# A change to a kernel

A Trainium2 kernel in raw Bass. Each change is traced through the code before it is run; then its result is given, and at the end why.

## The inputs

From the reference program:

~~~python
D_MODEL = 1024
BATCH = 1
SEQ = 512
DEPTH = 2
HEAD_DIM = 64
NSA_HEADS = 8
NSA_KV_GROUPS = 1
NSA_HPG = NSA_HEADS // NSA_KV_GROUPS
SB_HEADS = 4
SB_HEAD_DIM = 128
ROPE_THETA = 500000.0
ROT_DIM = HEAD_DIM // 4
CMP_BLOCK = 32
CMP_STRIDE = 16
CMP_HIDDEN = 256
SEL_BLOCK = 64
SEL_TOP_N = 8
WINDOW = 512
Q_BLOCK = 128
D_FF = 4 * D_MODEL
RMS_EPS = 1e-6
NSA_W = NSA_HEADS * HEAD_DIM
KV_W = NSA_KV_GROUPS * HEAD_DIM
SB_W = SB_HEADS * SB_HEAD_DIM
IN_W = NSA_W + 6 * KV_W + 3 * NSA_HEADS + 3 * SB_W + 2 * D_MODEL
GRID_W = 64
CTX_LEN = 256
N_MIXERS = 2
D_FF_2 = 4 * D_MODEL
N_MOD = 6
NORM_EPS = 1e-6
MLA_HEADS = 8
MLA_NOPE = 128
MLA_ROPE = 64
MLA_V = 128
MLA_Q_RANK = 384
MLA_KV_RANK = 256
ROPE_BASE = 10000.0
GLA_HEADS = 4
GLA_DK = D_MODEL // 2 // GLA_HEADS
GLA_DV = D_MODEL // GLA_HEADS
GLA_GATE_RANK = 16
GLA_TAU = 16.0
GLA_CHUNK = 64
_drawn_inputs = setup_inputs
def setup_inputs(seed=0):
    out = dict(first_inputs(seed))
    for name, value in second_inputs(seed + 1).items():
        if name != "x":
            out[name + "_2"] = value
    return out
def setup_inputs(seed=0):
    import zlib
    import numpy as np
    out = dict(_drawn_inputs(seed))
    spreads = {}
    factors = {'ctx_2': 2.671,
     'norm_g_2': 5.792,
     'mla_g_q_2': 8.0,
     'mla_g_kv_2': 8.0,
     'gla_b_gate_2': 6.349,
     'gla_g_o_2': 8.0}
    for name, (base, spread) in spreads.items():
        noise = np.random.default_rng([zlib.crc32(name.encode()), seed]).standard_normal(out[name].shape)
        drawn = base * np.exp(spread * noise) if base else spread * noise
        out[name] = jnp.asarray(drawn.astype(out[name].dtype))
    for name, factor in factors.items():
        out[name] = (out[name] * factor).astype(out[name].dtype)
    return out
~~~

## The kernel

This version passes the check below. Parts that the changes do not touch are left out, as marked.

~~~python
from contextlib import ExitStack, contextmanager
import numpy as np
import concourse.bass as bass
from concourse import mybir
F32 = mybir.dt.float32
F32R = mybir.dt.float32r
I32 = mybir.dt.int32
U32 = mybir.dt.uint32
ALU = mybir.AluOpType
ACT = mybir.ActivationFunctionType
AX_X = mybir.AxisListType.X
P = 128
D = 1024
KT = D // P
# ... lines 15 to 32 left out
FF_GROUPS = 8
# ... lines 34 to 36 left out
U_ADA = 24
ADA_W = U_ADA * 256 // FF_GROUPS
ADA_C = ADA_W // P
# ... lines 40 to 103 left out
def split_lo(dve, k, n, width=UNIT, it=0, per=0):
    dve.wait_ge(k.w_hi, n + 1 + per * it)
    dve.tensor_tensor(k.wlo[:, slot(k, n), 0:width], k.raw[:, n % 2, 0:width],
                      k.whi[:, slot(k, n), 0:width].bitcast(F32), ALU.subtract).then_inc(k.w_lo, 1)
def unit_ready(pe, k, n, it=0, per=0):
# ... lines 109 to 114 left out
        last = pe.matmul(out, wlo, xhi, start=False, stop=stop)
# ... lines 116 to 127 left out
        last = mm3(pe, outs, whi, wlo, xs, i == 0, i == len(w_tiles) - 1)
# ... lines 129 to 138 left out
class Norm:
    NAMES = ("squared", "summed", "root", "column", "inverse", "spread", "gathered")
    def __init__(self, k, name, src, kt, tok, bank, it=0, sems=None, adds=None):
        self.k, self.src, self.kt, self.tok, self.bank, self.it = k, src, kt, tok, bank, it
# ... lines 143 to 146 left out
        self.squared, self.summed, self.root, self.column, self.inverse, self.spread, self.gathered = self.sems
        self.sums = self.rb = k.ps[:, bank * 512:bank * 512 + tok]
        self.stat, self.nst = k.ps[:, 3584:3584 + self.nt], k.nst
    def at(self, it):
        return Norm(self.k, self.name, self.src, self.kt, self.tok, self.bank, it, self.sems)
    def act_square(self, act, t):
        k, tok = self.k, self.tok
        if t >= 2:
            act.wait_ge(self.summed, t - 1 + self.kt * self.it)
# ... lines 156 to 159 left out
    def act_root(self, act):
        act.wait_ge(self.summed, self.adds * (self.it + 1))
        act.activation(self.k.root[:, 0:self.tok], self.sums[0:1, :], ACT.Sqrt,
                       bias=self.k.c["eps"][0:1, 0:1]).then_inc(self.root, 1)
    def act_root_columns(self, act):
        act.wait_ge(self.summed, self.adds * (self.it + 1))
        act.activation(self.k.root_cols[:, 0:self.nt], self.stat, ACT.Sqrt,
                       bias=self.k.c["eps"][:, 0:1]).then_inc(self.column, 1)
    def act_all(self, act, before=None):
# ... lines 169 to 175 left out
    def pe_add(self, pe, t):
# ... lines 177 to 181 left out
        last.then_inc(self.summed, 1)
# ... lines 183 to 198 left out
    def act_square_cols(self, act, i, t, c0, w):
        k = self.k
        if i >= 2:
            act.wait_ge(self.summed, i - 1)
        act.activation(k.sqt[:, i % 2, c0:c0 + w], self.src[:, t, c0:c0 + w], ACT.Square,
                       scale=float((self.kt * P) ** -0.5)).then_inc(self.squared, 1)
    def pe_add_cols(self, pe, i, t, c0, w):
        k = self.k
        pe.wait_ge(self.squared, i + 1)
        pe.matmul(self.sums[:, c0:c0 + w], k.c["ones"], k.sqt[:, i % 2, c0:c0 + w],
                  start=t == 0, stop=t == self.kt - 1).then_inc(self.summed, 1)
    def act_context_first(self, act, before=None):
# ... lines 211 to 229 left out
    def pe_column_sums(self, pe):
# ... lines 231 to 234 left out
        last.then_inc(self.summed, self.adds)
    def pe_all(self, pe, before=5):
# ... lines 237 to 266 left out
class Normed:
    def __init__(self, k, name, norm, hi, lo, parts):
        self.k, self.norm, self.hi, self.lo, self.parts = k, norm, hi, lo, parts
        self.scaled, self.hi_done, self.lo_done = [k.sem(f"{name}_{s}") for s in ("scaled", "hi_done", "lo_done")]
    def dve(self, dve):
# ... lines 272 to 274 left out
        def lo(t):
            dve.wait_ge(self.hi_done, np_ * (t + 1))
            for c0, w, scale, shift in self.parts:
                src = k.sqt[:, t % 2, c0:c0 + w]
                hi = self.hi[:, t, c0:c0 + w].bitcast(F32)
                dst = self.lo[:, t, c0:c0 + w]
                if shift is None:
                    dve.tensor_tensor(dst, src, hi, ALU.subtract).then_inc(self.lo_done, 1)
                else:
                    dve.scalar_tensor_tensor(dst, src, shift[:, t:t + 1], hi, ALU.add,
                                             ALU.subtract).then_inc(self.lo_done, 1)
        for t in range(kt):
            if t >= 2:
                dve.wait_ge(self.lo_done, np_ * (t - 1))
            for c0, w, scale, shift in self.parts:
                dve.scalar_tensor_tensor(k.sqt[:, t % 2, c0:c0 + w], n.src[:, t, c0:c0 + w],
                                         scale[:, t:t + 1], n.rb[:, c0:c0 + w], ALU.mult,
                                         ALU.mult).then_inc(self.scaled, 1)
# ... lines 293 to 295 left out
    def act(self, act):
        k, n = self.k, self.norm
        np_ = len(self.parts)
        for t in range(n.kt):
            act.wait_ge(self.scaled, np_ * (t + 1))
# ... lines 301 to 305 left out
class Residual:
    def __init__(self, k, name, norm, x, parts):
        self.k, self.norm, self.x, self.parts = k, norm, x, parts
        self.scaled, self.even, self.odd = [k.sem(f"{name}_{s}") for s in ("scaled", "even", "odd")]
    def add(self, e, t, sem):
        n = self.norm
        e.wait_ge(self.scaled, len(self.parts) * (t + 1))
        e.tensor_tensor(self.x[:, t, 0:n.tok], self.x[:, t, 0:n.tok], n.src[:, t, 0:n.tok], ALU.add).then_inc(sem, 1)
    def dve(self, dve):
        n = self.norm
        for t in range(n.kt):
            for c0, w, scale in self.parts:
                dve.scalar_tensor_tensor(n.src[:, t, c0:c0 + w], n.src[:, t, c0:c0 + w], scale[:, t:t + 1],
                                         n.rb[:, c0:c0 + w], ALU.mult, ALU.mult).then_inc(self.scaled, 1)
# ... lines 320 to 326 left out
class Seam:
# ... lines 328 to 428 left out
    def dve_scale(self, dve, p, t):
# ... lines 430 to 432 left out
        dve.scalar_tensor_tensor(self.y[:, t, c], self.y[:, t, c], self.parts[p][0][:, t:t + 1], self.rows_bank(p),
                                 ALU.mult, ALU.mult).then_inc(self.s["scaled"], 1)
    def add(self, e, p, t, sem):
        c = self.cols(p)
        e.wait_ge(self.s["scaled"], KT * p + t + 1)
# ... lines 438 to 451 left out
    def dve_h_lo(self, dve, p, t):
        c, shift = self.cols(p), self.parts[p][2]
        dve.wait_ge(self.s["h_hi"], KT * p + t + 1)
        src, hi, lo = self.buffer(t, c), self.k.hhi[:, t, c].bitcast(F32), self.k.hlo[:, t, c]
        if shift is None:
            dve.tensor_tensor(lo, src, hi, ALU.subtract).then_inc(self.s["h_lo"], 1)
        else:
            dve.scalar_tensor_tensor(lo, src, shift[:, t:t + 1], hi, ALU.add, ALU.subtract).then_inc(self.s["h_lo"], 1)
class ProjectHead:
# ... lines 461 to 519 left out
    def first_weights(self, u, i, m):
        k = self.k
        a = i * 256 + m * P
        hi, lo = self.early if u == 0 else (k.whi[:, slot(k, self.n0 + 5), :], k.wlo[:, slot(k, self.n0 + 5), :])
        return hi[:, a:a + P], lo[:, a:a + P]
    def act(self, act):
        k, n0, seam = self.k, self.n0, self.seam
        def take(p, j):
# ... lines 528 to 534 left out
            act.activation(dst, src, ACT.Copy).then_inc(self.taken, 1)
# ... lines 536 to 544 left out
        for j in range(4, KT):
            take(0, j)
            if j == 5:
                n = n0 + 4
                act.wait_ge(k.w_loaded[n % 2], 16 * (n // 2 + 1))
                act.activation(self.early[0], k.raw[:, n % 2, :], ACT.Copy).then_inc(k.w_hi, 1)
# ... lines 551 to 568 left out
    def dve(self, dve):
# ... lines 570 to 576 left out
        for j in range(4, KT):
            seam.dve_gather(dve, 0, j)
            if j == 5:
                n = n0 + 4
                dve.wait_ge(k.w_hi, n + 1)
                dve.tensor_tensor(self.early[1], k.raw[:, n % 2, :], self.early[0].bitcast(F32),
                                  ALU.subtract).then_inc(k.w_lo, 1)
# ... lines 584 to 795 left out
def stage_compress(nc, k, b):
# ... lines 797 to 803 left out
    with nc.Block() as block:
# ... lines 805 to 845 left out
        def _(act):
# ... lines 847 to 849 left out
            for br in range(2):
                act.activation(b.ks_hi[:, br, :], b.kr[:, br, :], ACT.Copy, scale=K_SCALE).then_inc(k_hi, 1)
            act.activation(b.vhi, b.v, ACT.Copy).then_inc(v_hi, 1)
            act.activation(b.identr, k.c["ident"], ACT.Copy)
            act.activation(b.causalr, k.c["causal"], ACT.Copy)
            gelu_row(0)
            for h in range(HEADS):
                own, _ = head_rows(h)
                act.activation(b.qs[own, h, :], b.qr[own, h // 2, :], ACT.Copy).then_inc(q_hi, 1)
            gelu_row(1)
            for c in range(2):
                act.wait_ge(turned, c + 1)
                src = k.ps[:, 1024 + 512 * c:1024 + 512 * c + 2 * NCP].rearrange("p (h c) -> p h c", c=NCP)
                act.activation(b.hid[:, c, :, 0:NC], src[:, :, 0:NC], ACT.Copy).then_inc(copied, 1)
            act.wait_ge(outs_ready, 1)
            act.activation(b.kc[:, 0:NC], k.ps[:, 2048:2048 + NC], ACT.Copy)
            act.wait_ge(outs_ready, 2)
            act.activation(b.vc[0:NC, :], k.ps[0:NC, 2560:2560 + 64], ACT.Copy)
def stage_cmp_attention(nc, k, b):
    scored, masked, expd, probs, flipped, chain = (
        k.sem(f"ca_{s}") for s in ("scored", "masked", "exp", "probs", "flipped", "chain"))
    with nc.Block() as block:
# ... lines 872 to 887 left out
        def _(dve):
# ... lines 889 to 895 left out
            def bias_max(half):
# ... lines 897 to 907 left out
                dve.tensor_tensor(s, s, top.unsqueeze(3).to_broadcast([P, 2, HEADS, NC]), ALU.subtract).then_inc(masked, 1)
# ... lines 909 to 926 left out
        def _(act):
            def copy(t):
                act.wait_ge(flipped, t + 1)
                for g in range(2):
                    a = t * 512 + 2048 * g
                    act.activation(b.pct[0:NC, 4 * g:4 * g + 4, t * P:(t + 1) * P],
                                   k.ps[0:NC, a:a + 512].rearrange("p (h q) -> p h q", q=P), ACT.Copy)
# ... lines 934 to 939 left out
def stage_causal_attention(nc, k, b):
    names = ("scored", "maxed", "expd", "inverted", "scaled", "flipped", "pt_hi", "pt_lo", "summed", "hi_done", "lo_done")
# ... lines 942 to 955 left out
    with nc.Block() as block:
        @block.tensor
        def _(pe):
# ... lines 959 to 968 left out
            def flips(i):
                u, h, br, t = at_step(i)
                pe.wait_ge(s["scaled"], i + 1)
# ... lines 972 to 977 left out
            def values(u, part):
                h, br, j = u // 2, u % 2, QT - 1 - part
                bank = VALUES + (h % 2) * 512
                if br == 0 and part == 0:
# ... lines 982 to 984 left out
                if part == 0:
                    pe.wait_ge(s["pt_lo"], QT * (u + 1))
                out = k.ps[0:64, bank + j * P:bank + 512]
                hi, lo = b.pt[u % 2]
                vhi, vlo = b.vhi[:, j, 64 * br:64 * br + 64], b.vlo[:, j, 64 * br:64 * br + 64]
                pe.matmul(out, vhi, hi[:, j, j * P:SEQ], start=False, stop=True, skip_group_check=True)
                pe.matmul(out, vlo, hi[:, j, j * P:SEQ], start=False, stop=True, skip_group_check=True)
                last = pe.matmul(out, vhi, lo[:, j, j * P:SEQ], start=False, stop=True,
                                 skip_group_check=True)
                if j == 0:
                    last.then_inc(s["summed"], 1)
# ... lines 996 to 1006 left out
        def _(dve):
# ... lines 1008 to 1015 left out
            def low(i):
                u, h, br, t = at_step(i)
                w = (t + 1) * P
                hi, lo = (x[:, 0:t + 1, t * P:w] for x in b.pt[u % 2])
                dve.wait_ge(s["pt_hi"], i + 1)
                dve.tensor_tensor(lo, flip_tile(i, w).rearrange("p (j q) -> p j q", q=P), hi.bitcast(F32),
                                  ALU.subtract).then_inc(s["pt_lo"], 1)
            def head_low(h):
                bank, rows = VALUES + (h % 2) * 512, slice(64 * (h % 2), 64 * (h % 2) + 64)
                dve.wait_ge(s["hi_done"], h + 1)
                dve.tensor_tensor(b.onlo[rows, h // 2, :], k.ps[0:64, bank:bank + 512], b.onhi[rows, h // 2, :].bitcast(F32),
                                  ALU.subtract).then_inc(s["lo_done"], 1)
# ... lines 1028 to 1041 left out
        def _(pool):
            for i in range(STEPS):
# ... lines 1044 to 1046 left out
                pool.tensor_scalar(p, p, stat(i, 2), b.gate[:, t, 3 * h + 1 + br:3 * h + 2 + br], ALU.mult,
                                   ALU.mult).then_inc(s["scaled"], 1)
        @block.scalar
        def _(act):
# ... lines 1051 to 1058 left out
            def high(i):
# ... lines 1060 to 1062 left out
                if u >= 2:
                    act.wait_ge(s["summed"], u - 1)
                act.activation(b.pt[u % 2][0][:, 0:t + 1, t * P:w], flip_tile(i, w).rearrange("p (j q) -> p j q", q=P),
                               ACT.Copy).then_inc(s["pt_hi"], 1)
            def head_high(h):
                bank, rows = VALUES + (h % 2) * 512, slice(64 * (h % 2), 64 * (h % 2) + 64)
                act.wait_ge(s["summed"], 2 * h + 2)
                act.activation(b.onhi[rows, h // 2, :], k.ps[0:64, bank:bank + 512], ACT.Copy).then_inc(s["hi_done"], 1)
# ... lines 1071 to 1079 left out
def stage_stick_breaking(nc, k, b, stream, n0):
    names = ("zeroed", "staged", "scored", "absd", "expd", "logd", "soft", "totals", "weighed", "weights", "values", "summed", "hi_done",
# ... lines 1082 to 1085 left out
    with nc.Block() as block:
# ... lines 1087 to 1111 left out
        def head(pe, it, last_head):
# ... lines 1113 to 1130 left out
            last.then_inc(s["summed"], 1)
# ... lines 1132 to 1146 left out
        def _(dve):
            for it in range(SBH):
# ... lines 1149 to 1154 left out
                if it == 0:
# ... lines 1156 to 1158 left out
                    dve.tensor_tensor(b.early_lo, k.raw[:, n0 % 2, :], b.early_hi.bitcast(F32),
                                      ALU.subtract).then_inc(k.w_lo, 1)
                dve.wait_ge(s["summed"], it + 1)
                dve.tensor_copy(b.oshi[:, it, :], k.ps[:, 2048:2560]).then_inc(s["hi_done"], 1)
                dve.wait_ge(s["hi_done"], it + 1)
                dve.tensor_tensor(b.oslo[:, it, :], k.ps[:, 2048:2560], b.oshi[:, it, :].bitcast(F32),
                                  ALU.subtract).then_inc(s["lo_done"], 1)
        def stage_keys(act, H):
            act.activation(b.kst, b.sbk[:, H, :], ACT.Copy).then_inc(s["staged"], 1)
        def head_a(act, it, last_head):
# ... lines 1169 to 1183 left out
            act.wait_ge(s["summed"], it)
# ... lines 1185 to 1194 left out
def stage_merge(nc, k, b, stream, n0):
    names = ("ready", "taken_a", "taken_v", "gates", "part", "mixed", "hi_done", "lo_done")
# ... lines 1197 to 1199 left out
    with nc.Block() as block:
# ... lines 1201 to 1205 left out
        def _(pe):
            keep_busy(pe, k, 13)
            for it in range(TURNS):
                for pr in range(PAIRS):
                    for u in range(0 if it or pr else 1, 3):
                        n = n0 + 3 * pr + u
                        unit_ready(pe, k, n, it, per)
                        for g in range(2 if u == 2 else 1):
                            for m in range(2):
# ... lines 1215 to 1227 left out
                                elif g == 0:
# ... lines 1229 to 1236 left out
        def _(act):
            split_hi(act, k, n0 + 1)
            def turn(it, last_turn):
                for pr in range(PAIRS):
                    base = PAIRS * it + pr
                    for u in range(3):
# ... lines 1243 to 1253 left out
                        else:
                            for m in range(2):
                                act.wait_ge(s["mixed"], 2 * base + m + 1)
                                act.activation(b.mhi[:, 4 * it + 2 * pr + m, :], b.mt[:, m, :],
                                               ACT.Copy).then_inc(s["hi_done"], 1)
# ... lines 1259 to 1264 left out
        def _(dve):
            split_lo(dve, k, n0 + 1)
            def turn(it, last_turn):
                for pr in range(PAIRS):
                    base = PAIRS * it + pr
                    for u in range(3):
                        if u == 2:
# ... lines 1272 to 1276 left out
                            for m in range(2):
                                dve.wait_ge(s["ready"], 8 * base + 5 + m)
                                dve.wait_ge(s["taken_v"], 4 * base + 2)
                                dve.tensor_tensor(b.mt[:, m, :], k.ps[:, (6 + m) * 512:(7 + m) * 512], b.gt[:, 2 + m, :],
                                                  ALU.mult).then_inc(s["part"], 1)
                            for m in range(2):
                                dve.wait_ge(s["part"], 2 * base + m + 1)
                                dve.tensor_tensor(b.mt[:, m, :], b.mt[:, m, :], b.gt[:, m, :],
                                                  ALU.add).then_inc(s["mixed"], 1)
                            for m in range(2):
                                dve.wait_ge(s["hi_done"], 2 * base + m + 1)
                                i = 4 * it + 2 * pr + m
                                dve.tensor_tensor(b.mlo[:, i, :], b.mt[:, m, :], b.mhi[:, i, :].bitcast(F32),
                                                  ALU.subtract).then_inc(s["lo_done"], 1)
# ... lines 1291 to 1294 left out
            for it in range(TURNS):
                turn(it, it == TURNS - 1)
    return n0 + UNITS_MERGE
def stage_mlp(nc, k, name, stream, n0, y, hid_hi, hid_lo, tok, post, pre, last_unit, y_norm, head=None,
              ada=None):
    names = ("ready", "relu", "squared", "hid_hi", "hid_lo", "added")
# ... lines 1301 to 1307 stand in the diff
        res = Residual(k, f"{name}_r", n_post, k.x, post)
        n_pre = Norm(k, f"{name}_q", k.x, KT, tok, 5)
        normed = Normed(k, f"{name}_h", n_pre, k.hhi, k.hlo, pre)
    ring = 4
    T1, T2 = 4, KT
    last_u = n0 + UNITS_FF
    squares = (k.acc, k.diag)
    with nc.Block() as block:
        @block.sync
        def _(sp):
            def load_rows(it, j):
                sp.dma_start(ada.raw[j], ada.src(KT * it + j)).then_inc(loaded[j], 16)
# ... lines 1320 to 1323 left out
            if ada:
# ... lines 1325 to 1329 left out
            with sp.Fori(0, FF_GROUPS - 1) as it:
                for u in range(4, 6):
                    load_unit(sp, k, n0 + u, stream(n0 + u + 4 * it), it=it, per=4)
                if ada:
                    for j in range(KT):
                        sp.wait_ge(m["latent"], KT * it + j + 1)
                        sp.wait_ge(m["scaled"], KT * it + j + 1)
# ... lines 1337 to 1342 left out
        def _(pool):
# ... lines 1344 to 1347 left out
            if ada:
                with pool.Fori(0, FF_GROUPS) as it:
                    for j in range(1, KT):
                        pool.wait_ge(m["scaled"], KT * it + j + 1)
                        if j >= 2:
                            pool.wait_ge(m["context"], (KT - 1) * it + j - 1)
                        pool.tensor_tensor(ada.context, ada.context, ada.scaled[:, j % 2, :], ALU.add).then_inc(m["context"], 1)
        @block.tensor
        def _(pe):
            if head is None:
                n_post.pe_all(pe)
                n_pre.pe_all(pe, 9)
                unit_ready(pe, k, n0)
                first_tiles(pe, k, n0, 256, 2, tok, lambda i: normed.pe_wait(pe, i), s["ready"])
            else:
                head.pe(pe, s["ready"])
# ... lines 1364 to 1375 stand in the diff
                for j in range((2 if head is None else T1) if first else 0, T1 + T2):
                    u = j // 2 if j < T1 else 2 + (j - T1) // 4
                    n = n0 + u
                    if j in (0, 2, 4, 8):
                        unit_ready(pe, k, n, it, 4)
                    if j < T1:
                        if not first:
                            pe.wait_ge(s["added"], T2 * it - (T1 - 1 - j))
                    elif j < 2 * T1:
                        pe.wait_ge(s["relu"], T1 * it + (j - T1) + 1)
                    else:
                        pe.wait_ge(s["added"], T2 * it + j - 2 * T1 + 1)
                    _, outs = tile_out(k, j % ring, tok)
                    if j < T1:
                        last = dense_tile(pe, k, outs, unit_tiles(k, n, 0, KT, 256, j % 2), k.hhi, k.hlo, tok)
                    elif j == T1:
                        dense_tile(pe, k, outs, unit_tiles(k, n, 0, 4, 512, 0), hid_hi, hid_lo, tok,
                                   lambda i: pe.wait_ge(s["hid_lo"], T1 * it + i + 1), range(3))
                        first_outs = outs
                        continue
                    elif j == T1 + 1:
                        dense_tile(pe, k, outs, unit_tiles(k, n, 0, 4, 512, 1), hid_hi, hid_lo, tok, None, range(3))
                        pe.wait_ge(s["hid_lo"], T1 * it + T1)
# ... lines 1399 to 1401 left out
                    elif ada and j == T1 + T2 - 1:
# ... lines 1403 to 1406 left out
                    else:
                        last = dense_tile(pe, k, outs, unit_tiles(k, n, 0, 4, 512, (j - T1) % 4), hid_hi, hid_lo, tok)
                    last.then_inc(s["ready"], 1)
                if last_group:
                    if ada:
                        pe.wait_ge(m["out"], FF_GROUPS)
                    y_norm.pe_sum(pe)
            group(0, True)
            with pe.Fori(1, FF_GROUPS - 1) as it:
                group(it, False)
            group(FF_GROUPS - 1, False, True)
        @block.scalar
        def _(act):
# ... lines 1420 to 1426 left out
            def scale_rows(it, j):
                act.wait_ge(loaded[j], 16 * (it + 1))
                if j >= 3:
                    act.wait_ge(m["context"], (KT - 1) * it + j - 2)
                dst = ada.scaled[:, j % 2, :] if j else ada.context
                act.activation(dst, ada.raw[j], ACT.Copy, scale=k.cv[:, j, 1:2]).then_inc(m["scaled"], 1)
            def group(it, last_group):
                def hidden_hi(j):
                    act.wait_ge(s["relu"], T1 * it + j + 1)
                    act.activation(hid_hi[:, j, 0:tok], k.sqt[:, j % 2, 0:tok], ACT.Square).then_inc(s["hid_hi"], 1)
                for j in range(T1):
                    act.wait_ge(s["ready"], (T1 + T2) * it + j + 1)
                    base, _ = tile_out(k, j % ring, tok)
                    if j >= 2:
                        act.wait_ge(s["hid_lo"], T1 * it + j - 1)
                    act.activation(k.sqt[:, j % 2, 0:tok], k.ps[:, base:base + tok], ACT.Relu).then_inc(s["relu"], 1)
                    hidden_hi(j)
                    if j % 2:
                        split_hi(act, k, n0 + j // 2 + 2, (s["ready"], (T1 + T2) * it + j + 1), it=it, per=4)
                    if ada and j < 3:
                        scale_rows(it, j)
                if ada:
                    for j in range(3, KT):
# ... lines 1450 to 1463 stand in the diff
            y_norm.act_table(act)
            for t in range(KT):
                if ada and t == KT - 1:
                    take_rows(FF_GROUPS - 1)
                act.wait_ge(s["added"], T2 * (FF_GROUPS - 1) + t + 1)
                y_norm.act_square_behind(act, t)
        @block.vector
        def _(dve):
            if head is None:
                n_post.dve_all(dve)
# ... lines 1474 to 1479 left out
            def latent_rows(it, j):
                dve.wait_ge(loaded[j], 16 * (it + 1))
                if j:
                    dve.wait_ge(m["latent"], KT * it + j)
                    dve.scalar_tensor_tensor(ada.latent, ada.raw[j], k.cv[:, j, 0:1], ada.latent, ALU.mult,
                                             ALU.add).then_inc(m["latent"], 1)
# ... lines 1486 to 1491 stand in the diff
                    relu, sq = k.sqt[:, j % 2, 0:tok], squares[j % 2][:, 0:tok]
                    dve.tensor_tensor(sq, relu, relu, ALU.mult).then_inc(s["squared"], 1)
                    dve.wait_ge(s["squared"], T1 * it + j + 1)
                    dve.wait_ge(s["hid_hi"], T1 * it + j + 1)
                    dve.tensor_tensor(hid_lo[:, j, 0:tok], sq, hid_hi[:, j, 0:tok].bitcast(F32),
                                      ALU.subtract).then_inc(s["hid_lo"], 1)
                    if j % 2:
                        split_lo(dve, k, n0 + j // 2 + 2, it=it, per=4)
                    if ada:
                        latent_rows(it, j)
                for j in range(T2):
                    dve.wait_ge(s["ready"], (T1 + T2) * it + T1 + j + 1)
                    base, _ = tile_out(k, (T1 + j) % ring, tok)
                    src = k.ps[:, base:base + tok]
                    if first:
                        dve.tensor_copy(y[:, j, 0:tok], src).then_inc(s["added"], 1)
                    else:
# ... lines 1509 to 1514 stand in the diff
                        y_norm.dve_gather(dve, j - 1)
                if last_group:
                    y_norm.dve_gather(dve, T2 - 1)
            group(0, True, False)
            with dve.Fori(1, FF_GROUPS - 1) as it:
                group(it, False, False)
            group(FF_GROUPS - 1, False, True)
    k.turned_from = NEVER
    return last_u
def stage_residual(nc, k, name, y, tok, post, norm, next_norm=None, next_unit=None, prefetch=None, reset=None, units=(), store=None):
    res = Residual(k, f"{name}_r", norm, k.x, post)
    with nc.Block() as block:
# ... lines 1527 to 1539 left out
        def _(pe):
# ... lines 1541 to 1543 left out
            elif next_norm is not None:
                next_norm.pe_all(pe)
        @block.scalar
        def _(act):
# ... lines 1548 to 1552 left out
            elif next_norm is not None:
# ... lines 1554 to 1571 left out
def stage_rope_tables(nc, k, b, positions, inv_freq, inputs, norm, stream):
# ... lines 1573 to 1578 left out
    with nc.Block() as block:
# ... lines 1580 to 1623 left out
        def _(act):
            act.wait_ge(x_loaded, 32)
            for t in range(KT):
                if t == 2:
                    act.wait_ge(sined, 1)
                    act.activation(b.sin, b.sin, ACT.Sin)
                    act.activation(b.cos, b.cos, ACT.Sin)
                norm.act_square_behind(act, t)
# ... lines 1632 to 1637 stand in the diff
U_GLA = 4
UNITS_2 = U_DOWN + 1 + MH + 4 + UNITS_FF + U_GATE + U_GLA * GH + UNITS_FF
MLA_SCALE = float(192 ** -0.5)
def modulation(dve, k, b):
    biased, scales = k.sem("mod_biased"), k.sem("mod_scales")
    dve.tensor_tensor(b.mod, b.mod, b.ada_b.unsqueeze(3).to_broadcast([P, ADA_TURNS, KT, 2]),
# ... lines 1644 to 1651 left out
def parts_of(b, layer, norm, tok, shift=None):
    out = []
    for v, (c0, w) in enumerate(((0, SEQ), (SEQ, CTX))):
        if c0 < tok:
            part = (c0, w, b.sc[:, 4 * layer + norm, :, v])
            out.append(part if shift is None else part + (b.mod[:, 6 * layer + shift, :, v],))
    return out
def stage_norm_dense(nc, k, name, stream, n0, n_units, width, cols, out, tok, parts, norm, split=0, after=2, before=None, beyond=0):
# ... lines 1660 to 1662 left out
    with nc.Block() as block:
# ... lines 1664 to 1691 left out
        def _(act):
            normed.act(act)
            for j in range(n_units * per):
                act.wait_ge(ready, j + 1)
                base, _ = tile_out(k, j % ring, tok)
                act.activation(out[:, j, 0:tok], k.ps[:, base:base + tok], ACT.Copy).then_inc(taken, 1)
# ... lines 1698 to 1700 left out
def mla_weights_hi(act, k, b, n):
    act.wait_ge(k.w_loaded[n % 2], 16 * (n // 2 + 1))
    act.activation(b.mwhi, b.mraw, ACT.Copy).then_inc(k.w_hi, 1)
def mla_weights_lo(dve, k, b, n):
    dve.wait_ge(k.w_hi, n + 1)
    dve.tensor_tensor(b.mwlo, b.mraw, b.mwhi.bitcast(F32), ALU.subtract).then_inc(k.w_lo, 1)
def stage_values(nc, k, b, down, stream, n0):
# ... lines 1708 to 1718 left out
    with nc.Block() as block:
# ... lines 1720 to 1762 left out
        def _(act):
            def values(first, last):
                for j in range(first, last):
                    t, g = outs[j]
                    act.wait_ge(ready, j + 1)
                    act.activation(heads_of(k.hhi, t, g), psum_tile(j).rearrange("p (h d) -> p h d", d=P), ACT.Copy,
# ... lines 1769 to 1772 left out
            for i in range(2):
                act.activation(b.raw_hi[:, i, :], ckv[:, i, :], ACT.Copy, scale=b.g_kv[:, i:i + 1]).then_inc(raw_hi, 1)
# ... lines 1775 to 1786 left out
            for rows in (low, high):
                act.activation(b.kr_hi[rows, :], by_cos, ACT.Copy, scale=MLA_SCALE).then_inc(rounded, 1)
# ... lines 1789 to 1793 left out
        def _(dve):
            def values(first, last):
                for j in range(first, last):
                    t, g = outs[j]
                    dve.wait_ge(hi_done, j + 1)
                    dve.scalar_tensor_tensor(heads_of(k.hlo, t, g), psum_tile(j).rearrange("p (h d) -> p h d", d=P),
                                             kv.nst[:, t:t + 1], heads_of(k.hhi, t, g).bitcast(F32), ALU.mult,
                                             ALU.subtract).then_inc(taken, 1)
            kv.dve_gather(dve, 1)
            for i in range(2):
                dve.wait_ge(raw_hi, i + 1)
                dve.scalar_tensor_tensor(b.raw_lo[:, i, :], ckv[:, i, :], b.g_kv[:, i:i + 1], b.raw_hi[:, i, :].bitcast(F32),
                                         ALU.mult, ALU.subtract).then_inc(raw_lo, 1)
# ... lines 1807 to 1812 left out
            dve.wait_ge(q.summed, 3)
# ... lines 1814 to 1816 left out
            for rows in (low, high):
                dve.scalar_tensor_tensor(b.kr_lo[rows, :], by_cos, MLA_SCALE, b.kr_hi[low, :].bitcast(F32),
                                         ALU.mult, ALU.subtract)
# ... lines 1820 to 1826 left out
def stage_latent_attention(nc, k, b, stream, n0):
    names = ("projected", "scored", "maxed", "expd", "inverted", "scaled", "flipped", "pt_hi", "pt_lo", "summed", "hi_done",
             "lo_done", "taken_hi", "taken_lo", "rope_cos", "rope_added", "rope_hi", "rope_lo")
    s = {n: k.sem(f"la_{n}") for n in names}
    U = TOK // P
# ... lines 1832 to 1873 left out
    def turned(i):
        _, w = keys(i % U)
        cols = slice((i % 2) * P, (i % 2) * P + P)
        hi, lo = b.pt[(i // 2) % 2]
        return (k.ps[:, FLIPS:FLIPS + w].rearrange("p (j q) -> p j q", q=P), hi[:, 0:w // P, cols], lo[:, 0:w // P, cols])
    with nc.Block() as block:
# ... lines 1880 to 1890 left out
        def _(pe):
# ... lines 1892 to 1916 left out
            def flips(i):
                pe.wait_ge(s["scaled"], i + 1)
# ... lines 1919 to 1924 left out
            def values(h, pair):
                k0, w = keys(2 * pair)
                hi, lo = b.pt[(U // 2 * h + pair) % 2]
# ... lines 1928 to 1932 left out
                for j in range(n):
                    t = k0 // P + j
                    vhi, vlo = k.hhi[:, h, t * P:(t + 1) * P], k.hlo[:, h, t * P:(t + 1) * P]
                    pe.matmul(out, vhi, hi[:, j, :], start=j == 0, stop=False)
                    pe.matmul(out, vhi, lo[:, j, :], start=False, stop=False)
                    last = pe.matmul(out, vlo, hi[:, j, :], start=False, stop=j == n - 1)
                last.then_inc(s["summed"], 1)
# ... lines 1940 to 1957 left out
        def _(dve):
# ... lines 1959 to 1963 left out
            def take(h, what):
                qn_hi, qn_lo, kn_hi, kn_lo, qr = b.sets[h % 2]
                src = slot_tile((h, what), 0, TOK)
                if what == "qn":
                    dve.wait_ge(s["taken_hi"], 2 * h + 1)
                    dve.tensor_tensor(qn_lo, src, qn_hi.bitcast(F32), ALU.subtract).then_inc(s["taken_lo"], 1)
                elif what == "kn":
                    dve.wait_ge(s["taken_hi"], 2 * h + 2)
                    dve.scalar_tensor_tensor(kn_lo, src, MLA_SCALE, kn_hi.bitcast(F32), ALU.mult,
                                             ALU.subtract).then_inc(s["taken_lo"], 1)
# ... lines 1974 to 1982 left out
            def rope_low(h):
                qr = b.sets[h % 2][4]
                dve.wait_ge(s["rope_hi"], h + 1)
                dve.tensor_tensor(qr[HIGH, :], b.by_cos, qr[LOW, :].bitcast(F32), ALU.subtract).then_inc(s["rope_lo"], 1)
# ... lines 1987 to 1989 left out
            def low(i):
                src, hi, lo = turned(i)
                dve.wait_ge(s["pt_hi"], i + 1)
                dve.tensor_tensor(lo, src, hi.bitcast(F32), ALU.subtract).then_inc(s["pt_lo"], 1)
            def out_low(h):
                dve.wait_ge(s["hi_done"], h + 1)
                dve.tensor_tensor(k.hlo[:, h, :], k.ps[:, VALUES:VALUES + TOK], k.hhi[:, h, :].bitcast(F32),
                                  ALU.subtract).then_inc(s["lo_done"], 1)
# ... lines 1998 to 2025 left out
        def _(pool):
            for i in range(STEPS):
                p = probs(i)
                pool.wait_ge(s["inverted"], i + 1)
                pool.tensor_scalar(p, p, stat(i, 2), k.c["ones"][:, 0:1], ALU.mult, ALU.mult).then_inc(s["scaled"], 1)
        @block.scalar
        def _(act):
# ... lines 2033 to 2035 left out
            def take(h, what):
                qn_hi, qn_lo, kn_hi, kn_lo, qr = b.sets[h % 2]
                src = slot_tile((h, what), 0, TOK)
                if what == "qn":
                    act.wait_ge(s["projected"], 3 * h + 2)
                    act.activation(qn_hi, src, ACT.Copy).then_inc(s["taken_hi"], 1)
                elif what == "kn":
                    act.wait_ge(s["projected"], 3 * h + 3)
                    act.activation(kn_hi, src, ACT.Copy, scale=MLA_SCALE).then_inc(s["taken_hi"], 1)
            def rope_high(h):
                qr = b.sets[h % 2][4]
                act.wait_ge(s["rope_added"], h + 1)
                act.activation(qr[LOW, :], b.by_cos, ACT.Copy).then_inc(s["rope_hi"], 1)
# ... lines 2049 to 2055 left out
            def high(i):
                src, hi, lo = turned(i)
                act.wait_ge(s["flipped"], i + 1)
                if i % 2 == 0 and i >= 4:
                    act.wait_ge(s["summed"], i // 2 - 1)
                act.activation(hi, src, ACT.Copy).then_inc(s["pt_hi"], 1)
            def out_high(h):
                act.wait_ge(s["summed"], 3 * h + 3)
                act.activation(k.hhi[:, h, :], k.ps[:, VALUES:VALUES + TOK], ACT.Copy).then_inc(s["hi_done"], 1)
# ... lines 2065 to 2088 left out
def stage_gla(nc, k, b, a, stream, n0, normed):
# ... lines 2090 to 2116 left out
    with nc.Block() as block:
# ... lines 2118 to 2137 left out
        def turn_p(pe, it, last_turn):
# ... lines 2139 to 2208 left out
            last.then_inc(s["summed"], 1)
# ... lines 2210 to 2282 left out
        def turn_v(dve, it, last_turn):
# ... lines 2284 to 2292 left out
            for d in range(2):
                dve.wait_ge(s["logd"], 2 * it + d + 1)
                link(dve.scalar_tensor_tensor(g[d], g[d], 0.0, tail[d], ALU.min, ALU.subtract))
                link(dve.tensor_tensor_scan(cum[d], b.reset, g[d], 0.0, ALU.mult, ALU.add))
                total = chunked(cum[d])[:, :, CH - 1:CH]
                if d == 0:
                    dve.tensor_tensor(chunked(tail[0]), total.to_broadcast([P, NCH, CH]), chunked(cum[0]),
                                      ALU.subtract).then_inc(s["ends"], 1)
                    split_lo(dve, k, R, it=it, per=4)
                else:
                    link(dve.tensor_tensor(tail[1], cum[1], g[1], ALU.subtract))
                    dve.tensor_tensor(chunked(b.kt[:, 1, :]), total[:, 0:LAT].to_broadcast([P, LAT, CH]),
                                      chunked(tail[1][:, 0:SEQ]), ALU.subtract).then_inc(s["ends"], 1)
# ... lines 2306 to 2346 left out
            for t in range(2):
                dve.wait_ge(s["hi_done"], 2 * it + t + 1)
                dve.tensor_tensor(b.o_lo[:, t, :], b.of[:, t, :], b.o_hi[:, t, :].bitcast(F32),
                                  ALU.subtract).then_inc(s["lo_done"], 1)
# ... lines 2351 to 2369 left out
        def v_pair(act, pair, P0):
            a = V_AT[2 * pair]
            act.wait_ge(s["projected"], P0 + 3 + pair)
            act.activation(b.v[:, 2 * pair:2 * pair + 2, :].rearrange("p a b -> p (a b)"), k.ps[:, a:a + 512],
                           ACT.Copy).then_inc(s["taken_v"], 1)
        def take_q(act, head):
            act.wait_ge(s["projected"], TILES * head + 1)
            act.activation(b.q, Q_OUT[0], ACT.Copy, scale=float(P ** -0.5)).then_inc(s["taken_q"], 1)
        def take_k(act, head):
            act.wait_ge(s["projected"], TILES * head + 2)
            act.activation(b.k, k.ps[:, 1024:1024 + TOK], ACT.Copy).then_inc(s["taken_k"], 1)
        def turn_a(act, it, last_turn):
# ... lines 2382 to 2412 left out
            for d in range(2):
                act.wait_ge(s["flipped"], 2 * it + d + 1)
                act.activation(b.ket[:, d, :, :].rearrange("p a b -> p (a b)"), k.ps[:, PS_T[d]:PS_T[d] + TOK],
                               ACT.Copy).then_inc(s["turned"], 1)
            if not last_turn:
                split_hi(act, k, OUT, (s["projected"], P0 + 7), it=it, per=4)
            act.wait_ge(s["summed"], it + 1)
# ... lines 2420 to 2422 left out
            for t in range(2):
                act.activation(b.of[:, t, :], k.ps[:, PS_O[t]:PS_O[t] + 512], ACT.Copy).then_inc(s["o_out"], 1)
# ... lines 2425 to 2429 left out
            for t in range(2):
                act.wait_ge(s["value"], 2 * it + t + 1)
                act.activation(b.o_hi[:, t, :], b.of[:, t, :], ACT.Copy).then_inc(s["hi_done"], 1)
# ... lines 2433 to 2439 left out
        def _(act):
            normed.act(act)
            act.wait_ge(s["low_out"], 1)
            for c0, w, at in LOW_AT:
                act.activation(b.lr[:, c0:c0 + w], k.ps[:, at:at + w], ACT.Copy).then_inc(s["low"], 1)
# ... lines 2445 to 2451 left out
def second_block(nc, k, a, b):
    at = k.at
# ... lines 2454 to 2470 left out
    b.pt = [[at(f"mla_pt_{part}{i}", [P, TOK // P, 256], F32R, 183 + 12 * i + 6 * j) for j, part in enumerate(("hi", "lo"))]
# ... lines 2472 to 2507 left out
def second_arrays(g, a):
# ... lines 2509 to 2514 left out
    a["ada_w"] = np.stack([g["ada_w_2"][l].reshape(KT, P, FF_GROUPS, ADA_W).transpose(2, 0, 1, 3).reshape(FF_GROUPS * KT, P, ADA_W)
# ... lines 2516 to 2554 left out
def first_block(nc, k, a):
    at = k.at
# ... lines 2557 to 2598 left out
    b.ff_hi, b.ff_lo = at("ff_first_hi", [P, UNIT], F32R, 177), at("ff_first_lo", [P, UNIT], F32R, 185)
    b.gt, b.mt = at("gt", [P, 4, SEQ], F32, 161), at("mt", [P, 2, SEQ], F32, 169)
    ada = Bag()
    ada.raw = []
    for kb in (145, 191):
        raw = at(f"ada_raw{kb}", [P, KT // 2, ADA_W], F32, kb)
# ... lines 2605 to 2610 stand in the diff
        stream = lambda n: a["stream"][layer * UNITS_1 + n]
        ada.layer, ada.src = layer, lambda n: a["ada_w"][layer, n]
        b.w2_src = [a["cmp_w2"][layer, c] for c in range(2)]
        b.cw_src = [a["cmp_w1"][layer, u] for u in range(UNITS_CMP)]
        b.pe_src = [a["cmp_pe"][layer, c] for c in range(2)]
        rings(k, "qkv", 175)
# ... lines 2617 to 2626 left out
        n = stage_mlp(nc, k, "ff", stream, n + 4, y, hid_hi, hid_lo, SEQ, None, None, UNITS_1, ff_norm, wo, ada)
# ... lines 2628 to 2647 left out
    at = k.at
# ... lines 2649 to 2651 left out
def build(nc, a):
    with ExitStack() as es:
# ... lines 2654 to 2681 left out
        k.ps = es.enter_context(nc.psum_tensor("ps", [P, 4096], F32))[:]
        origin = -(-nc.sbuf_base // 32) * 32
        def at(name, shape, dt, kb):
            return nc.alloc_sbuf_tensor_at(name, shape, dt, offset=origin + int(kb * 1024))[:]
        k.at, k.rings, k.turned_from = at, {}, NEVER
        k.consts = consts = at("consts", [P, len(CONSTS) * P], F32, 0)
        k.c = {n: consts[:, i * P:(i + 1) * P] for i, n in enumerate(CONSTS)}
        k.c["eps"] = k.c["small"][:, 0:1]
        k.x = at("x", [P, KT, TOK], F32, 7)
        k.raw = at("w_raw", [P, 2, UNIT], F32, 31)
        k.sqt, k.acc, k.diag = at("sq", [P, 2, TOK], F32, 47), at("acc", [P, TOK], F32, 53), at("diag", [P, TOK], F32, 56)
# ... lines 2693 to 2698 stand in the diff
def feature_major(t):
    n, d = t.shape
    return np.ascontiguousarray(t.T.reshape(d // P, P, n).transpose(1, 0, 2))
def units(w, kt, cols, n):
    w = np.concatenate([w, np.zeros((w.shape[0], n * cols - w.shape[1]), w.dtype)], 1) if w.shape[1] < n * cols else w
    return w.reshape(kt, P, n, cols).transpose(2, 1, 0, 3).reshape(n, P, kt * cols)
def mlp_units(w1, w2):
    out = []
    for g in range(FF_GROUPS):
# ... lines 2708 to 2751 left out
~~~

## The check

Each version is built for the chip and then run in the instruction-level simulator with its race detector on. The run must end, and the outputs must be finite and agree with the reference within bounds. A version can fail by a data race, a semaphore race, a deadlock, NaN or inf, wrong values, a read of memory that it has not written, or a refusal by the build. The simulator fills memory that was never written with NaN and refuses most reads of bytes that still belong to an earlier tile.

## Change 1, to the kernel above

~~~diff
--- before.py
+++ after.py
@@ -1301,7 +1301,7 @@
     s = {n: k.sem(f"{name}_{n}") for n in names}
     if ada:
         loaded = [k.sem(f"{name}_ada_loaded{i}") for i in range(KT)]
-        names = ("latent", "scaled", "context", "summed", "out")
+        names = ("latent", "scaled", "context", "hi", "lo", "summed", "out")
         m = {n: k.sem(f"{name}_ada_{n}") for n in names}
     if head is None:
         n_post = Norm(k, f"{name}_p", y, KT, tok, 1)
@@ -1364,12 +1364,11 @@
             def sum_rows(it, quarter):
                 if quarter == 0:
                     pe.wait_ge(m["out"], it)
-                    pe.wait_ge(m["latent"], KT * (it + 1))
-                    pe.wait_ge(m["context"], (KT - 1) * (it + 1))
+                    pe.wait_ge(m["lo"], 2 * (it + 1))
                 for c, v in [(c, v) for c in range(ADA_C) for v in range(2)][3 * quarter:3 * quarter + 3]:
-                    part = (ada.latent, ada.context)[v]
-                    last = pe.matmul(k.ps[:, 3584 + 2 * c + v:3585 + 2 * c + v], part[:, c * P:(c + 1) * P],
-                                     k.c["ones"][:, 0:1], start=True, stop=True)
+                    out = k.ps[:, 3584 + 4 * c + 2 * v:3586 + 4 * c + 2 * v]
+                    pe.matmul(out, ada.hi[:, v, c * P:(c + 1) * P], ada.ones, start=True, stop=False)
+                    last = pe.matmul(out, ada.lo[:, v, c * P:(c + 1) * P], ada.ones, start=False, stop=True)
                 if quarter == 3:
                     last.then_inc(m["summed"], 1)
             def group(it, first, last_group=False):
@@ -1450,14 +1449,22 @@
                         scale_rows(it, j)
                 if not last_group:
                     split_hi(act, k, n0 + 4, (s["ready"], (T1 + T2) * it + 8), it=it, per=4)
+                if ada:
+                    sums_hi(it)
                 if not last_group:
                     split_hi(act, k, n0 + 5, (s["ready"], (T1 + T2) * it + 12), it=it, per=4)
                 if ada and not last_group:
                     take_rows(it)
+            def sums_hi(it):
+                act.wait_ge(m["context"], (KT - 1) * (it + 1))
+                act.wait_ge(m["latent"], KT * (it + 1))
+                act.activation(ada.hi[:, 0, :], ada.latent, ACT.Copy).then_inc(m["hi"], 1)
+                act.activation(ada.hi[:, 1, :], ada.context, ACT.Copy).then_inc(m["hi"], 1)
             def take_rows(it):
                 act.wait_ge(m["summed"], it + 1)
                 act.activation(k.mod[:, bass.ds((FF_GROUPS * ada.layer + it) * 2 * ADA_C, 2 * ADA_C)],
-                               k.ps[:, 3584:3584 + 2 * ADA_C], ACT.Copy).then_inc(m["out"], 1)
+                               k.ps[:, 3584:3584 + 4 * ADA_C].rearrange("p (c z) -> p c z", z=2)[:, :, 0],
+                               ACT.Copy).then_inc(m["out"], 1)
             with act.Fori(0, FF_GROUPS - 1) as it:
                 group(it, False)
             group(FF_GROUPS - 1, True)
@@ -1486,6 +1493,10 @@
                 else:
                     dve.wait_ge(m["summed"], it)
                     dve.tensor_scalar(ada.latent, ada.raw[0], k.cv[:, 0, 0:1], None, ALU.mult).then_inc(m["latent"], 1)
+            def sums_lo(it, v):
+                part = (ada.latent, ada.context)[v]
+                dve.wait_ge(m["hi"], 2 * it + v + 1)
+                dve.tensor_tensor(ada.lo[:, v, :], part, ada.hi[:, v, :].bitcast(F32), ALU.subtract).then_inc(m["lo"], 1)
             def group(it, first, last_group):
                 for j in range(T1):
                     dve.wait_ge(s["relu"], T1 * it + j + 1)
@@ -1509,6 +1520,8 @@
                         dve.tensor_tensor(y[:, j, 0:tok], src, y[:, j, 0:tok], ALU.add).then_inc(s["added"], 1)
                     if ada and j < KT - T1:
                         latent_rows(it, T1 + j)
+                    elif ada and j in (5, 6):
+                        sums_lo(it, j - 5)
                     if j % 4 == 3 and not last_group:
                         split_lo(dve, k, n0 + 4 + j // 4, it=it, per=4)
                     if last_group and j:
@@ -1632,6 +1645,7 @@
             act.wait_ge(inputs_loaded, 16 * len(inputs[2:]))
             norm.act_table(act)
             norm.act_root_columns(act)
+            act.activation(k.ones, k.c["ones"][:, 0:2], ACT.Copy)
             act.activation(k.cv, k.cv, ACT.Silu).then_inc(silu, 1)
             act.wait_ge(silu, 1)
 U_DOWN, U_GATE = 3, 1
@@ -2605,6 +2619,8 @@
         ada.raw = [*ada.raw, *(raw[:, i, :] for i in range(KT // 2))]
     ada.latent, ada.context = at("ada_latent", [P, ADA_W], F32, 177), at("ada_context", [P, ADA_W], F32, 180)
     ada.scaled = at("ada_scaled", [P, 2, ADA_W], F32, 183)
+    ada.hi, ada.lo = at("ada_sum_hi", [P, 2, ADA_W], F32R, 183), at("ada_sum_lo", [P, 2, ADA_W], F32R, 177)
+    ada.ones = k.ones
     y = at("y1", [P, KT, SEQ], F32, 161)
     hid_hi, hid_lo = at("hid_hi1", [P, 4, SEQ], F32R, 129), at("hid_lo1", [P, 4, SEQ], F32R, 137)
     with nc.Fori(0, DEPTH) as layer, k.sem_scope():
@@ -2693,6 +2709,7 @@
         k.nst, k.root = at("norm_stat", [P, 8], F32, 59), k.acc[0:1, :]
         k.root_cols = at("norm_roots", [P, 8], F32, 59.0625)
         k.tiny = at("tiny", [P, 1], F32, 207.75)
+        k.ones = at("ones_r", [P, 2], F32R, 207.78125)
         k.cv, k.mod = at("cvec", [P, KT, 2], F32, 59.25), at("mod", [P, ADA_TURNS * KT * 2], F32, 207)
         second = first_block(nc, k, a)
         second_block(nc, k, a, second)
~~~

### Trace

1. The diff, hunk by hunk.
- Semaphores `hi` and `lo` join the dict `m`.
- PE `sum_rows`: waits on `m["lo"]`; two F32R matmuls per (c, v) into two columns at `3584 + 4*c + 2*v` (bank 7).
- ACT: `sums_hi(it)` inside `group`, outside both `if not last_group` guards; `take_rows` reads every second of 24 columns.
- DVE: new `sums_lo(it, v)`.
- DVE: it is called at T2 steps j = 5 and 6.
- `stage_rope_tables`: ACT writes `k.ones`, two columns.
- `ada.hi` at 183 KiB, `ada.lo` at 177 KiB, `ada.ones = k.ones`.
- `k.ones` is placed at 207.78125 KiB.

2. Bytes. `ADA_W` = 24*256/8 = 768, so one row is 3072 bytes, 3 KiB. `ada.hi` covers 183 to 189, exactly `ada.scaled`. `ada.lo` covers 177 to 183: half 0 is `ada.latent`, half 1 is `ada.context`. `k.ones` starts at 212,768 bytes and ends at 212,776; `k.tiny` occupied 212,736 to 212,740. 208 KiB is 212,992, leaving 216 bytes less the unprinted origin. `k.mod` is 16*12 = 192 floats, 768 bytes, ending at 207.75. No printed buffer overlaps; the growth is 36 bytes, so a refusal is unlikely.

3. `k.ones`. Is its source loaded? `norm.act_root_columns(act)` just before uses `k.c["eps"]` from the same `consts` tensor and waits on sums that PE makes with the constants. The const DMA lines are left out, but those reads already require it. The write precedes `act.activation(k.cv, ...).then_inc(silu, 1)` and `act.wait_ge(silu, 1)`; the Trainium skill (ScalarE page) does not spell out completion order, but its PSUM page calls that queue strict FIFO. The consumer is in a later `nc.Block`. First use is after the write.

4. PSUM values. For c=0, v=0 the first matmul starts over columns 3584:3586, clears the bank's bits and sets its own; the lo matmul with `start=False` adds. The next pair is c=0, v=1 at 3586:3588. Could a later clear spoil an earlier pair? As the Trainium skill's "PSUM — Partial Sum Buffer" says, a start clears bits and not data, and every pair is closed before the next starts. The last pair, c=5, v=1, is 3606:3608, inside the bank. Each pair sums hi*1 + lo*1 over partitions.

5. `take_rows`. 24 columns as `(c z)` with z=2, element 0, give columns 0, 2, ..., 22. Index 2c+v maps to column 4c+2v, the old order, 12 values into a 12-wide slice of `k.mod`. It reads on ACT, which may read PSUM. This closes.

6. Legality. Stationary slices are [128,128] F32R, moving is [128,2] F32R, output is [128,2] F32 in PSUM. DVE's `sums_lo` has SBUF inputs starting at partition 0 in both cases, and writes SBUF. Its output coincides element for element with `part`, so the in-place subtraction has no shifted overlap.

7. Overwriting `scaled` with `hi`. For it=0, `sums_hi` waits for `context` 7 and `latent` 8. Context 7 is Pool's last addition, so every `scaled` half has been read. `lo[:, 0]` is written after `hi` ≥ 1, when ACT has read `latent`; `lo[:, 1]` after `hi` ≥ 2, when ACT has read `context`. PE waits `lo` ≥ 2. For it=3 the values are context 28, latent 32, hi 7 and 8, lo 8. No other incrementer of `hi` or `lo` appears.

8. Reuse in the next turn. ACT writes `ada.context` and `ada.scaled` only after `take_rows(it)` waited `summed` ≥ it+1. DVE's row 0 waits `m["summed"], it` before rewriting `latent`. Pool adds after ACT's `scaled` increments. PE has then finished with hi and lo, so the aliases are ordered.

9. Progress in a middle turn, it=3. ACT passes `split_hi(n0+4)` at ready 36+8 = 44, then waits for latent 32. DVE produces that at T2 step j=3 through `latent_rows(it, T1 + j)`, needing ready 44 and coming before `split_lo(n0+4)`. PE reaches ready 44 with units n0 to n0+3, whose `split_hi` ACT has already issued. ACT continues, DVE takes `sums_lo` at j=5 and 6 with ready 46 and 47. The printed branch for `ada and j == T1 + T2 - 1` is tile 11, after ready 47; its body and lines 1399-1401 are left out. No cycle shows in this turn.

10. The last turn, it=7, differs. DVE has `if last_group and j: ... y_norm.dve_gather(dve, j - 1)`. Its order is:
- T1 j=0..3: latent rows 0..3, `latent` reaches 56+4 = 60.
- T2 j=0: add, row 4, `latent` 61.
- T2 j=1: add, row 5, `latent` 62, then gather(0).
- T2 j=2: add, row 6, `latent` 63, then gather(1).
- T2 j=3: add, row 7, `latent` 64, then gather(2).

11. ACT in turn 7: relu and square steps, `scale_rows`, no `split_hi` for the next group, then the new `sums_hi(7)`, which waits `m["latent"]` ≥ 8*8 = 64. Only after `group(FF_GROUPS - 1, True)` returns do `y_norm.act_table(act)` and the loop with `y_norm.act_square_behind(act, t)` run. So no square of y exists until `latent` is 64.

12. Does a gather need those squares? The body of `dve_gather` is left out. Printed calls bound it: ACT's `act_square_behind` is the only printed producer of the norm's squares in this stage, and gather(t) follows `added` for tile t by one DVE step. Could gather(0) be empty, tile 0 serving as the initial sum? The stage `stage_values` calls only `kv.dve_gather(dve, 1)` for its two-tile `ckv`, which suggests exactly that. Then gather(1) is still real work on tiles 0 and 1, and it stands at j=2, with `latent` at 63.

13. The cycle under either reading: DVE is held at gather(0) or gather(1) with `latent` 62 or 63, until ACT squares tile 0 or 1. ACT is held in `sums_hi(7)` until 64. The increment to 64 is DVE's row 7 at j=3, behind that gather in its own stream. Pool, sync and PE do not increment `latent`. Before the change ACT had no `latent` wait here; its late sums work was `take_rows(FF_GROUPS - 1)` put at t == KT-1, which let seven squares go first.

14. Could the race detector speak earlier? Steps 7 and 8 found the new aliases ordered in turns 0 to 6, and no NaN source appears, since hi, lo and ones are fully written before their reads. The stall in the first layer's last feed-forward turn comes before any output.

15. Weighing. The cycle of step 13 holds on every schedule, resting only on `dve_gather` waiting for ACT's squares, which its purpose requires. The rest (two extra semaphores, 36 bytes of SBUF, aliasing) closes or is remote. The forecast is a hang in group 7: ACT waits for `latent` 64 while DVE waits for a square of y.

Verdict before the run: it deadlocks (chance of passing: 8 in 100).

### Result

The version deadlocked.

~~~text
DeadlockException: Deadlock detected!
simulate(): machine quiescent with 12 timeline(s) still parked — deadlock:
  Core 0: DVE waits for ACT, ACT waits for DVE.
  The program has branches, so an instruction said to be still to come may never run.
  Core 0: DVE is stuck at I-6994 (TensorTensor, kernel.py:197): ff_norm_squared (Sem182) is 0 and must be >= 2. ACT I-6545 (Activation, kernel.py:187) would add 1, but comes 3 instructions after I-6541, where ACT is stuck; 7 more instructions would add to it.
  Core 0: ACT is stuck at I-6541 (Activation, kernel.py:1461): ff_ada_latent (Sem222) is 63 and must be >= 64. DVE I-6736 (TensorScalarPtr, kernel.py:1495) adds 1 on each pass of its loop, and DVE is stuck in that loop at I-6994; 23 more instructions would add to it.
  Core 0: SP 
~~~

## Trying a fix

Step 13, in its gather(1) reading: DVE holds at `ff_norm_squared` 0 of 2, ACT in `sums_hi(7)` at `ff_ada_latent` 63 of 64. The repair must let ACT square tiles 0 and 1 before that wait, yet supply `hi` before DVE's `sums_lo` at j = 5.

~~~diff
--- before.py
+++ after.py
@@ -1450,5 +1450,5 @@
                 if not last_group:
                     split_hi(act, k, n0 + 4, (s["ready"], (T1 + T2) * it + 8), it=it, per=4)
-                if ada:
+                if ada and not last_group:
                     sums_hi(it)
                 if not last_group:
@@ -1471,4 +1471,6 @@
             y_norm.act_table(act)
             for t in range(KT):
+                if ada and t == 4:
+                    sums_hi(FF_GROUPS - 1)
                 if ada and t == KT - 1:
                     take_rows(FF_GROUPS - 1)
~~~

Squares 0 to 3 now precede the wait for `latent` 64, so gather(1) passes and DVE reaches row 7 at j = 3. `hi` 15 and 16 follow before square 4, in time for `sums_lo` at j = 5 and 6, and `lo` 16 frees PE before `take_rows` at t = 7. Counts stay equal. The main risks are the left-out bodies of `dve_gather` and `act_square_behind`, and a later fault that the hang hid. Chance of passing: 86 in 100.

The patched version passed the check.

The run confirms that the program ends and its values agree; the patched version was not run on a chip. The patch cures the fault: `hi` and `lo` still form the sums, and only group 7's `hi` moves behind squares 0 to 3. "The repair must let ACT square tiles 0 and 1 before that wait" is too strong: DVE could issue row 7 ahead of gather(1). No run separates the two hunks.

## Why change 1 failed

The deciding rule comes from the code and message: a wait holds back everything later in its engine's stream. Before the change ACT's last group held no wait for `latent`, so the squares waited for `added` but not for `latent`, and the late `take_rows` stood behind seven of them. The same two waits would stall a chip (not run), since the increments are missing whatever the timing.

The trace in hindsight. The forecast was right, and steps 10 to 13 decided it.

Step 9 is false in one place: "PE reaches ready 44 with units n0 to n0+3". Ready 44 in turn 3 is tiles 0 to 7, and `u = j // 2 if j < T1 else 2 + (j - T1) // 4` gives units n0 to n0+2; n0+3 starts at tile 8.

Step 12 rested on the left-out body of `dve_gather` and guessed that gather(0) is empty; the message fits that, since DVE got past j = 1. Step 3 leaned on left-out load lines. The patched version settles for the simulator the doubts on aliases, columns and space in steps 2 to 8.

To carry over. When a wait is added to a loop body whose last trip is peeled, trace that last trip on every engine involved: check that the awaited increment does not stand behind another engine's wait for work that this engine issues only after the added wait.
